# Conditioned multi-layer network with gated mixing, attention, Hyena and MLP

A Trainium2 kernel in raw Bass, and a series of changes to it. Each change is traced through the code, then its result is given.

The kernel keeps the activations `x` in SBUF and runs four mixers, a filter stage, attention, Hyena and two MLPs over them. Weights arrive in panels, are split into high and low parts by act and pool, and `mm3` forms each product from three matmuls into four `ps` banks, with the four-bank `psx` for sums, transposes and scores. Every instruction issued through `emit` raises a counter and returns a `Mark`; engines wait on marks, often under names such as `rel0` or `relx1` that release a buffer. `norm` counts its per-tile work on separate `norm_act`, `norm_dve` and `norm_pool` counters. `loop` traces a body once dry to learn its increments, then emits a hardware loop, with `carry` naming what the first trip must wait for.

## The inputs

The reference program's inputs, by name, type and shape:

~~~text
x: float32 [1, 512, 1024]
norm_gain: float32 [4, 1024]
a_w_in: float32 [2, 1024, 6144]
a_v_gain: float32 [2, 2048]
a_w_s: float32 [2, 8, 128, 128]
a_b_s: float32 [2, 8, 128]
a_w_out: float32 [2, 2048, 1024]
b_w_in: float32 [1, 1024, 10240]
b_q_gain: float32 [1, 3, 128]
b_k_gain: float32 [1, 3, 128]
b_w_out: float32 [1, 1024, 1024]
c_w_in: float32 [1, 1024, 4096]
c_w_grp: float32 [1, 4, 512, 512]
c_scale: float32 [1, 2048]
c_w_out: float32 [1, 2048, 1024]
c_2: float32 [1, 1024]
ctx_2: float32 [1, 256, 1024]
c_ctx_2: float32 [1024]
w_mod_2: float32 [2, 1024, 6144]
b_mod_2: float32 [2, 6144]
norm_mix_pre_2: float32 [2, 1024]
norm_mix_post_2: float32 [2, 1024]
norm_mlp_pre_2: float32 [2, 1024]
norm_mlp_post_2: float32 [2, 1024]
w_mlp_in_2: float32 [2, 1024, 4096]
w_mlp_out_2: float32 [2, 4096, 1024]
attn_w_qkv_2: float32 [1, 1024, 3072]
attn_w_out_2: float32 [1, 1024, 1024]
attn_lambda_2: float32 [1, 4, 64]
attn_subln_2: float32 [1, 128]
hy_w_in_2: float32 [1, 1024, 3072]
hy_b_in_2: float32 [1, 3072]
hy_w_short_2: float32 [1, 3, 3072]
hy_b_short_2: float32 [1, 3072]
hy_filt_w1_2: float32 [1, 33, 64]
hy_filt_b1_2: float32 [1, 64]
hy_filt_w2_2: float32 [1, 2, 64, 64]
hy_filt_b2_2: float32 [1, 2, 64]
hy_filt_freq_2: float32 [1, 64]
hy_filt_w_out_2: float32 [1, 64, 2048]
hy_bias_2: float32 [1, 1024]
hy_w_out_2: float32 [1, 1024, 1024]
hy_b_out_2: float32 [1, 1024]
cv_w_pw1_2: float32 [0, 1024, 2048]
cv_b_pw1_2: float32 [0, 2048]
cv_w_dw_2: float32 [0, 31, 1024]
cv_b_dw_2: float32 [0, 1024]
cv_ln_g_2: float32 [0, 1024]
cv_ln_b_2: float32 [0, 1024]
cv_w_pw2_2: float32 [0, 1024, 1024]
cv_b_pw2_2: float32 [0, 1024]
~~~

## The kernel

This version passes the check below. Parts that the changes do not touch are left out, as marked.

~~~python
from contextlib import ExitStack
import numpy as np
import concourse.bass as bass
from concourse import mybir
F32 = mybir.dt.float32
F32R = mybir.dt.float32r
BF16 = mybir.dt.bfloat16
ALU = mybir.AluOpType
ACT = mybir.ActivationFunctionType
AX = mybir.AxisListType
P = 128
S = 512
D = 1024
KD = D // P
TT = S // P
CTX = 256
CT = CTX // P
AW = 2 * D
DFF = 4 * D
NEG = -1e30
EPS = 1e-6
LAM_INIT = 0.8 - 0.6 * float(np.exp(-0.3 * 0))
CREDIT = 4096
# ... lines 24 to 33 left out
class Program:
# ... lines 35 to 51 left out
    def dma_counter(self, name):
        self.ctr[name] = Counter(self.sem(name), 16)
        return name
    def emit(self, e, fn, ctr=None, name=None):
        c = self.ctr[ctr or e]
        if not self.dry:
            self.put_waits(e)
            fn(self.eng[e]).then_inc(c.sem, c.step)
        c.const += c.step
        m = Mark(c, c.const, tuple(self.loops))
        if name:
            self.name(name, m)
        return m
# ... lines 65 to 68 left out
    def name(self, name, m):
        self.names[name] = m
        if self.dry and self.drytab is not None:
            self.drytab[name] = (m.ctr, m.const - self.drystart[m.ctr])
        elif self.loops:
            self.loops[-1].seen.add(name)
# ... lines 75 to 95 left out
    def wait(self, e, *marks):
        if self.dry:
            return
        for m in marks:
            if isinstance(m, str):
                m = self.last(m)
            if m is not None:
                self.asked[e].append((m.ctr, self.value(m), (m.levels, m.const - m.back)))
# ... lines 104 to 116 left out
    def loop(self, n, body, carry=()):
        for e, *names in carry:
            self.wait(e, *[x for x in names if x in self.names])
            if self.loops:
                self.pin(e)
        ctrs = list(self.ctr.values())
        saved_names, saved_tab, saved_start = dict(self.names), self.drytab, (self.drystart if self.dry else None)
        start = {c: c.const for c in ctrs}
        self.dry += 1
        self.drytab, self.drystart = {}, start
        body(0)
        table = self.drytab
        per = {c: c.const - start[c] for c in ctrs}
        self.dry -= 1
        self.drytab, self.drystart = saved_tab, saved_start
        if self.dry:
            for c in ctrs:
                c.const = start[c] + per[c] * n
            for k, (c, rel) in table.items():
                self.drytab[k] = (c, start[c] + per[c] * (n - 1) + rel - self.drystart[c])
            return
        for c in ctrs:
            c.const = start[c]
        self.names = saved_names
        for e in self.eng:
            self.put_waits(e)
        with self.nc.Fori(0, n) as i:
            self.loops.append(Loop(i, n, per, start, table))
            body(i)
            for e in self.eng:
                self.put_waits(e)
            self.loops.pop()
        for c in ctrs:
            c.const = start[c] + per[c] * n
        if self.loops:
            self.loops[-1].seen.update(table)
    def A(self, fn, *waits, name=None):
        self.wait("act", *waits)
        return self.emit("act", fn, name=name)
    def pin(self, e):
        if not self.dry:
            self.put_waits(e)
            self.eng[e].sem_inc(self.pins, 1)
# ... lines 160 to 167 left out
    def V(self, fn, *waits, name=None):
        self.wait("dve", *waits)
        return self.emit("dve", fn, name=name)
    def G(self, fn, *waits, name=None):
        self.wait("pool", *waits)
        return self.emit("pool", fn, name=name)
    def T(self, fn, *waits, name=None):
        self.wait("pe", *waits)
        return self.emit("pe", fn, name=name)
PACKS = [
# ... lines 178 to 191 left out
def build(nc, I, out):
    ctx = ExitStack()
    with ctx:
        def sem(name):
            return ctx.enter_context(nc.semaphore(name))
        def sb(name, shape, dt=F32, st=ctx):
            return st.enter_context(nc.sbuf_tensor(name, shape, dt))
# ... lines 199 to 210 left out
        NCOL = sum(r for pk in PACKS for _, r in pk)
        PK = sb("PK", [P, NCOL])
        mod = sb("mod", [P, 112])
        GC = sb("GC", [P, 2, 5, KD])
# ... lines 215 to 221 left out
        ps = [ctx.enter_context(nc.psum_tensor(f"ps{b}", [P, S], F32)) for b in range(4)]
        psx = ctx.enter_context(nc.psum_tensor("psx", [P, 4, S], F32))
        kspec = nc.dram_tensor("kspec", (2, TT, P, D), F32).ap()
# ... lines 225 to 285 left out
        def split_panel(s):
            c = pr.ctr[raw[s]]
            pr.wait("act", Mark(c, c.const, tuple(pr.loops), back=-16), "pe_slot%d" % s)
            mh = pr.emit("act", lambda e: e.activation(Wh[:, s, :], Wr[:, s, :], ACT.Copy), ctr="hi")
            pr.wait("pool", mh)
            pr.emit("pool", lambda e: e.tensor_tensor(Wl[:, s, :], Wr[:, s, :], Wh[:, s, :].bitcast(F32), ALU.subtract), ctr="lo")
        def panel(src, tiles, epis, more=True, pre=None, mid=None):
            s = load_panel(src)
            if more:
                split_panel(1 - s)
            if pre:
                pre()
            pr.wait("pe", split_done(0))
            for n, (tile, epi) in enumerate(zip(tiles, epis)):
                m = tile(s)
                if n == len(tiles) - 1:
                    pr.name("pe_slot%d" % s, m)
                epi(m)
                if mid and n == 0:
                    mid()
        def mm3(o, ah, al, bh, bl, first, last):
            pr.raw("pe", lambda e: e.matmul(o, ah, bh, start=first, stop=False))
            pr.raw("pe", lambda e: e.matmul(o, ah, bl, start=False, stop=False))
            return lambda e: e.matmul(o, al, bh, start=False, stop=last)
        def wpart(W, s, k, c0, c1, kt=KD):
            return W[:, s, :].rearrange("p (k n) -> p k n", k=kt)[:, k, c0:c1]
        def tile_F(n, hi, lo, bank, ready=None, kt=KD, cols=S, width=None):
            def go(s):
                pr.wait("pe", "rel%d" % bank)
                m = None
                for k in range(kt):
                    if ready:
                        pr.wait("pe", ready(k))
                    f = mm3(ps[bank][:, 0:cols], wpart(Wh, s, k, n * P, n * P + P, kt), wpart(Wl, s, k, n * P, n * P + P, kt),
                            hi[:, k, :], lo[:, k, :], k == 0, k == kt - 1)
                    if k < kt - 1:
                        pr.raw("pe", f)
                    else:
                        m = pr.emit("pe", f)
                return m
            return go
        def tile_T(pair, hi, lo, bank, ready=None):
            def go(s):
                pr.wait("pe", "rel%d" % bank)
                m = None
                for j, t in enumerate(pair):
                    for k in range(KD):
                        if ready:
                            pr.wait("pe", ready(k))
                        f = mm3(ps[bank][:, j * 256:(j + 1) * 256], hi[:, k, t * P:(t + 1) * P], lo[:, k, t * P:(t + 1) * P],
                                wpart(Wh, s, k, 0, 256), wpart(Wl, s, k, 0, 256), k == 0, k == KD - 1)
                        if k < KD - 1 or t != pair[-1]:
                            pr.raw("pe", f)
                        else:
                            m = pr.emit("pe", f)
                return m
            return go
        CARRY = [("pe", "rel0", "rel1", "rel2", "rel3"), ("act", "pe_slot0", "pe_slot1")]
        def ksrc(w, k0, n0):
            return w.rearrange("(k p) n -> p k n", p=P)[:, bass.ds(k0, KD), bass.ds(n0, 256)]
        def now(e):
            c = pr.ctr[e]
            return Mark(c, c.const, tuple(pr.loops))
        def new_phase(*more):
            for e in ("act", "dve", "pe", "pool") + more:
                pr.wait(e, now("act"), now("dve"), now("pe"), now("pool"), now("norm_act"), now("norm_dve"), now("norm_pool"))
        def rms_sum(src, o, *waits, cols=S, name=None):
            pr.wait("pe", *waits)
            for t in range(cols // P):
# ... lines 355 to 357 left out
                else:
                    return T(fn, name=name)
        def square_sum(k, *waits, cols=S):
            return T(lambda e: e.matmul(psx[:, 2, 0:cols], ones[:], sq[:, k % 2, 0:cols], start=(k == 0), stop=(k == KD - 1)),
                     *waits, name="sqr%d" % (k % 2))
        def rms_inverse(m, n_feat, o, r=0, cols=S):
            n = cols // P
            m = A(lambda e: e.activation(rc[:, r, 0:n], o[:, 0:n], ACT.Sqrt, bias=eps[:, 0:1], scale=1.0 / n_feat),
                  m, "rc%d" % r)
            return V(lambda e: e.reciprocal(rc[:, r, 0:n], rc[:, r, 0:n]), m)
        def rms_spread(m, o, *waits, r=0, cols=S):
            pr.wait("pe", m, *waits)
            for t in range(cols // P):
# ... lines 371 to 390 left out
        split_panel(0)
        pr.wait("pe", m_x, m_id, "ones")
        for k in range(KD):
            b = k % 4
# ... lines 395 to 403 left out
        pr.wait("pe", m_c)
        off = 0
        for n, pk in enumerate(PACKS):
            r = sum(c for _, c in pk)
            m = T(lambda e: e.transpose(psx[:, 0, off:off + r], rows[0:r, n, :], ident[0:r, 0:r]))
            off += r
        m = V(lambda e: e.tensor_copy(PK[:], psx[:, 0, 0:NCOL]), m, name="PK")
        pr.name("relx0", m)
        m = A(lambda e: e.activation(sc2[:, :, 0], PK[:, col["c_2"]:col["c_2"] + KD], ACT.Silu), "PK")
        m_sc = A(lambda e: e.activation(sc2[:, :, 1], PK[:, col["c_ctx_2"]:col["c_ctx_2"] + KD], ACT.Silu), name="sc2")
        def norm(gain, bias=None, srcx=x, hi=Ah, lo=Al, free="pe_all", cols=S, tag="h", summed=None):
            def on(e, fn, *waits):
                pr.wait(e, *waits)
                return pr.emit(e, fn, ctr="norm_" + e)
            if summed is None:
                m = rms_inverse(rms_sum(acc, psx[:, 2, :], "acc", "relx2", cols=cols, name="acc_read"), D, psx[:, 2, :], cols=cols)
                pr.name("relx2", m)
                m = rms_spread(m, psx[:, 3, :], "relx3", cols=cols)
                r, free_r = psx[:, 3, 0:cols], "relx3"
            else:
                r, free_r = rs[:, 0, 0:cols], "rsr0"
                m = A(lambda e: e.activation(r, psx[:, 2, 0:cols], ACT.Sqrt, bias=eps[:, 0:1], scale=1.0 / D), summed, free_r, name="relx2")
                m = V(lambda e: e.reciprocal(r, r), m)
            for e in ("act", "dve", "pool"):
                pr.wait(e, free)
            pend = []
            def fin(k, mh):
                t, h = tmp[:, k % 4, 0:cols], hi[:, k, :].bitcast(F32)
                m = on("pool" if k % 2 else "dve", lambda e: e.tensor_tensor(lo[:, k, :], t, h, ALU.subtract), mh)
                pr.name("%s%d" % (tag, k), m)
                pr.name("tmp%d" % (k % 4), m)
            for k in range(KD):
                t = tmp[:, k % 4, 0:cols]
                mt = on("dve", lambda e: e.scalar_tensor_tensor(t, srcx[:, k, :], gain(k), r, ALU.mult, ALU.mult), m, "tmp%d" % (k % 4))
                if k == KD - 1:
                    pr.name(free_r, mt)
                if bias:
                    on("act", lambda e: e.activation(hi[:, k, :], t, ACT.Identity, bias=bias(k)), mt)
                    mh = on("act", lambda e: e.activation(t, t, ACT.Identity, bias=bias(k)))
                else:
                    mh = on("act", lambda e: e.activation(hi[:, k, :], t, ACT.Copy), mt)
                pend.append((k, mh))
                if len(pend) > 1:
                    fin(*pend.pop(0))
            while pend:
                fin(*pend.pop(0))
        def y_ready(k):
            return "y%d" % k
        def h_ready(k):
            return "h%d" % k
        def out_product(w, k0, final, hi=Yh, lo=Yl, last_panels=False):
            if final:
                m0 = V(lambda e: e.memset(acc[:], 0.0), "acc_read", name="accw")
            def body(i, last=False):
                def epi(b):
                    def go(m):
                        n = i * 4 + b
                        mx = V(lambda e: e.tensor_tensor(x[:, bass.ds(n, 1), :], x[:, bass.ds(n, 1), :],
                                                         ps[b][:].rearrange("p (a n) -> p a n", a=1), ALU.add),
                               m, name="rel%d" % b)
                        if final:
                            ms = Ad(lambda e: e.activation(sq[:, b % 2, :].rearrange("p (a n) -> p a n", a=1),
                                                           x[:, bass.ds(n, 1), :], ACT.Square), mx, "sqr%d" % (b % 2))
                            V(lambda e: e.tensor_tensor(acc[:], acc[:], sq[:, b % 2, :], ALU.add), ms, "accw", name="accw")
                            pr.name("sqr%d" % (b % 2), pr.names["accw"])
                    return go
# ... lines 470 to 478 left out
        pr.dma_counter("modw1")
        def mod_load(layer, nb, kp):
            src = I["w_mod_2"][layer].rearrange("(k p) n -> p k n", p=P)[:, 2 * kp:2 * kp + 2, bass.ds(nb * 512, 512)]
            pr.wait("act", "modr%d" % (kp % 2))
            pr.emit("act", lambda e: e.dma_start(modw[:, kp % 2, :, :], src), ctr="modw%d" % (kp % 2), name="modl%d" % (kp % 2))
        def mod_use(kp, accs):
            for r in range(2):
                k = 2 * kp + r
                for who, t, nm in accs:
                    w = modw[:, kp % 2, r, :]
                    if k == 0:
                        m = V(lambda e: e.tensor_scalar(t, w, sc2[:, k, who:who + 1], None, ALU.mult), "modl0", "sc2", nm, name=nm)
                    else:
                        m = V(lambda e: e.scalar_tensor_tensor(t, w, sc2[:, k, who:who + 1], t, ALU.mult, ALU.add),
                              "modl%d" % (kp % 2), nm, name=nm)
            pr.name("modr%d" % (kp % 2), m)
        def mod_sum(nb, accs):
            pr.wait("pe", *[nm for _, _, nm in accs])
            pr.pin("pe")
            for who, t, nm in accs:
                for r in range(4):
                    m = T(lambda e: e.matmul(psx[:, 1, bass.ds(nb * 4 + (64 * who + r), 1)], t[:, r * P:(r + 1) * P], ones[:, 0:1],
                                             start=True, stop=True))
                pr.name(nm, m)
            pr.name("modsum", m)
        pr.dma_counter("lda")
        def mixer_a(layer, j, summed=None, load_ahead=None):
            win, wout = I["a_w_in"][j], I["a_w_out"][j]
            wsr = vst[:].rearrange("p a n -> p (a n)").rearrange("p (g n) -> p g n", g=8)
            new_phase()
            m_ws = pr.emit("act", lambda e: e.dma_start(wsr, I["a_w_s"][j].rearrange("g i j -> i g j")), ctr="lda")
            m_ws = pr.emit("act", lambda e: e.dma_start(bA[:].rearrange("p g n -> p (g n)"),
                                                        I["a_b_s"][j].rearrange("g i -> (g i)").partition_broadcast(P)), ctr="lda")
            norm(lambda k: pc("norm_gain", layer * KD + k), free="h_free", summed=summed)
            m_cm = G(lambda e: e.affine_select(out=wsr, in_=wsr, compare_op=ALU.is_ge, fill=0.0, base=0,
                                               pattern=[[0, 8], [-1, P]], channel_multiplier=1), m_ws)
            V(lambda e: e.memset(ssA[:, 0:4], 0.0), name="ssA")
            pr.wait("pe", "sc2", "relx1")
            pr.wait("dve", m_ws)
            def v_body(i):
                def epi(q, pair, b):
                    def go(m):
                        for jj, t in enumerate(pair):
                            A(lambda e: e.activation(sq[:, jj, 0:256], ps[b][:, jj * 256:(jj + 1) * 256], ACT.Square,
                                                     accum_out=ssA[:, 4 + 4 * q + t:5 + 4 * q + t]),
                              m, "ssr%d" % q, "sqa%d" % jj, name="sqa%d" % jj)
                        for jj, t in enumerate(pair):
                            mv = V(lambda e: e.tensor_scalar(vA[:, t, bass.ds(i * 512 + q * 256, 256)],
                                                             ps[b][:, jj * 256:(jj + 1) * 256], 1.0, None, ALU.mult), "sqa1")
                        pr.name("rel%d" % b, mv)
                        if b % 2:
                            V(lambda e: e.tensor_tensor(ssA[:, 0:4], ssA[:, 0:4], ssA[:, 4 + 4 * q:8 + 4 * q], ALU.add),
                              "sqa1", "ssA", name="ssA")
                            pr.name("ssr%d" % q, pr.names["ssA"])
                    return go
                accs = [(0, macc[:], "mac0")] + ([(1, szA[:, 0, :], "mac1")] if j == 0 else [])
                def use(q):
                    mod_use(2 * q, accs)
                    mod_use(2 * q + 1, accs)
                for q in range(2):
                    panel(ksrc(win, 0, AW + i * 512 + q * 256),
                          [tile_T((0, 1), Ah, Al, 2 * q, h_ready), tile_T((2, 3), Ah, Al, 2 * q + 1, h_ready)],
                          [epi(q, (0, 1), 2 * q), epi(q, (2, 3), 2 * q + 1)],
                          pre=lambda: (mod_load(j, i, 2 * q), mod_load(j, i, 2 * q + 1), q and use(q)),
                          mid=lambda: q or use(q))
                mod_sum(i, accs)
            carry_mod = [("act", "modr0", "modr1"), ("dve", "mac0", "mac1")]
            pr.loop(4, v_body, carry=CARRY + carry_mod + [("act", "ssr0", "ssr1", "sqa0", "sqa1"), ("dve", "ssA")])
            pr.wait("pe", m_cm)
            for g in range(8):
                b = 2 + g // 4
                pr.wait("pe", "relx%d" % b)
                m = T(lambda e: e.transpose(psx[:, b, (g % 4) * P:(g % 4) * P + P], wsr[:, g, :], ident[:]))
                if g % 4 == 3:
                    m = V(lambda e: e.tensor_copy(wsT[:, g - 3:g + 1, :].rearrange("p g n -> p (g n)"), psx[:, b, :]), m,
# ... lines 554 to 559 left out
            for half in range(2):
                def body(i):
                    def epi_z(f):
                        def go(m):
                            A(lambda e: e.activation(szA[:, f, :], ps[f][:], ACT.Silu), m, "szr%d" % f, name="rel%d" % f)
                        return go
                    def epi_u(f):
                        def go(m):
                            pr.name("ut%d" % f, m)
                        return go
# ... lines 570 to 579 left out
                    for f in range(2):
                        pr.wait("pe", "vsw%d" % f, "relx%d" % (2 * f))
                        pr.pin("pe")
                        for t in range(TT):
                            fn = lambda e: e.matmul(psx[:, 2 * f, t * P:(t + 1) * P], vst[:, f, t * P:(t + 1) * P],
                                                    wsT[:, bass.ds(q, 1), :].rearrange("p a n -> p (a n)"), start=True, stop=True)
                            if t < TT - 1:
                                pr.raw("pe", fn)
                            else:
                                T(fn, name="vst%d" % f)
                    m_mix = [pr.names["vst0"], pr.names["vst1"]]
                    panel(ksrc(win, 0, q * 256), [tile_F(0, Ah, Al, 2), tile_F(1, Ah, Al, 3)], [epi_u(0), epi_u(1)],
                          pre=lambda: (mod_load(j, q + 4, 2), mod_load(j, q + 4, 3)),
                          mid=lambda: (mod_use(2, accs), mod_use(3, accs)))
                    mod_sum(q + 4, accs)
                    pend = []
                    for f in range(2):
                        gcol = PK[:, bass.ds(col["a_v_gain"] + j * 16 + q * 2 + f, 1)]
                        bb = bA[:, bass.ds(q, 1), :].to_broadcast([P, TT, P])
                        y = tmp[:, f, :]
                        y3 = y.rearrange("p (t n) -> p t n", t=TT)
                        m = V(lambda e: e.scalar_tensor_tensor(y3, psx[:, 2 * f, :].rearrange("p (t n) -> p t n", t=TT), gcol, bb,
                                                               ALU.mult, ALU.add), m_mix[f], "tmp%d" % f, name="relx%d" % (2 * f))
                        m = V(lambda e: e.tensor_tensor(y, y, szA[:, f, :], ALU.mult), m, "rel%d" % f, name="szr%d" % f)
                        m = V(lambda e: e.tensor_tensor(y, y, ps[2 + f][:], ALU.mult), m, "ut%d" % f, name="rel%d" % (2 + f))
                        mh = Ad(lambda e: e.activation(Yh[:, bass.ds(i * 2 + f, 1), :], y.rearrange("p (a n) -> p a n", a=1), ACT.Copy), m)
                        pend.append((f, mh))
                    for f, mh in pend:
# ... lines 608 to 612 left out
                pr.loop(4, body, carry=CARRY + carry_mod + [("act", "szr0", "szr1"), ("dve", "vst0", "vst1", "tmp0", "tmp1"),
                                                            ("pe", "relx0", "relx2")])
                for k in range(KD):
                    pr.name("y%d" % k, now("dve"))
                pr.name("h_free", now("pe"))
                if half and load_ahead:
                    load_ahead()
                out_product(wout, half * KD, half == 1)
            bc = col["b_mod_2"] + 48 * j
            V(lambda e: e.tensor_tensor(mod[:, 48 * j:48 * j + 48], psx[:, 1, 0:48], PK[:, bc:bc + 48], ALU.add), "modsum", name="relx1")
            if j == 0:
                V(lambda e: e.tensor_tensor(mod[:, 96:112], psx[:, 1, 64:80], PK[:, bc:bc + 16], ALU.add), name="relx1")
        def split_tile(src, m, k, hi=None, lo=None, dyn=False, slot=None, name=None):
            hi = Yh if hi is None else hi
            lo = Yl if lo is None else lo
            s3 = src.rearrange("p (a n) -> p a n", a=1)
            mh = (Ad if dyn else A)(lambda e: e.activation(hi[:, bass.ds(k, 1), :], s3, ACT.Copy), m)
            m = V(lambda e: e.tensor_tensor(lo[:, bass.ds(k, 1), :], s3, hi[:, bass.ds(k, 1), :].bitcast(F32), ALU.subtract), mh)
            if slot:
                pr.name(slot, m)
            if name:
# ... lines 634 to 645 left out
        NB = [min(2, j + 1) + 2 * (j + 1) for j in range(TT)]
        MOFF = [sum(NB[:j]) * P for j in range(TT)]
        def blocks(j):
            return [(0, t) for t in range(max(0, j - 1), j + 1)] + [(g, t) for g in (1, 2) for t in range(j + 1)]
        def mixer_b():
            win, wout = I["b_w_in"][0], I["b_w_out"][0]
            new_phase()
            HM = 27 * P // 2
# ... lines 654 to 663 left out
            def body(i):
                cnt = [0]
                pend = []
                def flush():
                    while pend:
                        pend.pop(0)()
                def epi_qk(dst, gain, b):
                    def go(m):
                        flush()
# ... lines 673 to 697 left out
                    def go(m):
                        A(lambda e: e.activation(sq[:, f, :], ps[b][:], ACT.Silu), m, "sqr%d" % f, name="rel%d" % b)
                        pr.name("z%d" % f, pr.names["rel%d" % b])
# ... lines 701 to 716 left out
                def scores(hh, j):
                    W, u, v = NB[j] * P, j % 2, j
                    po = 0 if u == 0 else 1024
                    pr.wait("pe", *qk_done, "relx0", "relx1", "relx2")
                    runs = []
                    for pos, (g, t) in enumerate(blocks(j)):
# ... lines 723 to 746 left out
                def flip(n):
# ... lines 748 to 750 left out
                    tb, nm = turn[n % 3]
                    pr.wait("pe", done[u][0], nm)
                    for r in range(w):
                        m = T(lambda e: e.transpose(tb[:, r * P:(r + 1) * P], PB[:, po + r * P:po + (r + 1) * P], ident[:]))
# ... lines 755 to 808 left out
        def mixer_c():
# ... lines 810 to 817 left out
            for g in range(4):
# ... lines 819 to 835 left out
                    def go(m):
                        A(lambda e: e.activation(szC[:, n, :], ps[b][:], ACT.Silu), m, "szr%d" % n, name="rel%d" % b)
                        pr.name("z%d" % n, pr.names["rel%d" % b])
# ... lines 839 to 856 left out
                if g % 2:
                    out_product(wout, (g // 2) * KD, g == 3)
        def product_to_yt(w, k0, bias=None, add=False, squares=False, loops=True, more=True):
            if squares:
                V(lambda e: e.memset(acc[:], 0.0), "acc_read", name="accw")
            def body(i, more=True):
                def epi(b):
                    def go(m):
                        n = i * 4 + b
                        p3 = ps[b][:].rearrange("p (a n) -> p a n", a=1)
                        if add:
                            mx = V(lambda e: e.tensor_tensor(yt[:, bass.ds(n, 1), :], yt[:, bass.ds(n, 1), :], p3, ALU.add), m, "ytw", name="rel%d" % b)
                        elif bias:
                            mx = V(lambda e: e.tensor_scalar(yt[:, bass.ds(n, 1), :], p3, PK[:, bass.ds(col[bias] + n, 1)], None, ALU.add),
                                   m, name="rel%d" % b)
                        else:
                            mx = V(lambda e: e.tensor_scalar(yt[:, bass.ds(n, 1), :], p3, 1.0, None, ALU.mult), m, name="rel%d" % b)
                        if squares:
                            ms = Ad(lambda e: e.activation(sq[:, b % 2, :].rearrange("p (a n) -> p a n", a=1), yt[:, bass.ds(n, 1), :],
                                                           ACT.Square), mx, "sqr%d" % (b % 2))
                            V(lambda e: e.tensor_tensor(acc[:], acc[:], sq[:, b % 2, :], ALU.add), ms, "accw", name="accw")
                            pr.name("sqr%d" % (b % 2), pr.names["accw"])
                    return go
# ... lines 880 to 890 left out
            pr.name("y_free", now("pe"))
        def post(l, which, last=False, zero=False):
            m = rms_inverse(rms_sum(acc, psx[:, 3, :], "acc", "relx3", name="acc_read"), D, psx[:, 3, :])
            m = rms_spread(m, psx[:, 3, :])
            pr.wait("pool", now("act"))
            ms, mp = None, None
            for k in range(KD):
                t = tmp[:, k % 4, :]
                mt = V(lambda e: e.scalar_tensor_tensor(t, yt[:, k, :], GC[:, l, which, k:k + 1], psx[:, 3, :], ALU.mult, ALU.mult),
                       m, "tmp%d" % (k % 4))
                mx = (G if k % 2 else V)(lambda e: e.tensor_tensor(x[:, k, :], x[:, k, :], t, ALU.add), mt, name="tmp%d" % (k % 4))
                pr.name("xw%d" % k, mx)
                if zero:
                    pr.name("ytw", G(lambda e: e.memset(yt[:, k, :], 0.0), mt))
                if last:
                    continue
                ms = A(lambda e: e.activation(sq[:, k % 2, :], x[:, k, :], ACT.Square), mx, "sqr%d" % (k % 2))
                mp = square_sum(k, ms, "relx2")
            pr.name("relx3", mt)
            return mp
        def merged_gains():
            def mcol(l, c, who=0):
                o = 96 if who else 48 * l
                return mod[:, o + 8 * c:o + 8 * c + 8]
# ... lines 915 to 922 left out
            pr.wait("act", m)
        def shift(l, c, who=0):
            o = (96 if who else 48 * l) + 8 * c
            return lambda k: mod[:, o + k:o + k + 1]
# ... lines 927 to 935 left out
        def attention2():
# ... lines 937 to 951 left out
            def body(i):
                def epi_lat(dst, b):
                    def go(m):
                        m = A(lambda e: e.activation(dst, ps[b][:], ACT.Copy), m, "qk_free", name="rel%d" % b)
                        rope(dst, ropeD, m)
                    return go
                def epi_ctx(dst, b):
                    def go(m):
                        V(lambda e: e.tensor_copy(dst, ps[b][:, 0:CTX]), m, "qk_free", name="rel%d" % b)
                    return go
                def epi_v(t0, c0, b):
                    def go(m):
                        V(lambda e: e.tensor_copy(VD[:, t0:t0 + 2, c0:c0 + 256], ps[b][:].rearrange("p (t n) -> p t n", t=2)),
                          m, "qk_free", name="rel%d" % b)
# ... lines 966 to 982 left out
                NK = S + CTX
# ... lines 984 to 1061 left out
                while left:
                    left = left()
                pr.name("qk_free", now("pe"))
            pr.loop(2, body, carry=CARRY + [("act", "qk_free", "y_free", "tmp0", "tmp2", "sqr0", "sqr1", "acch", "p1", "pd0", "pd1"),
                                            ("dve", "qk_free", "y_free", "tmp1", "tmp3"),
                                            ("pe", "relx0", "relx1", "relx2", "relx3")])
            for k in range(KD):
                pr.name("y%d" % k, now("dve"))
            pr.name("h_free", now("pe"))
            pr.name("rsr0", pr.last("p1"))
            pr.name("rsr1", pr.last("p1"))
            new_phase()
            product_to_yt(wout, 0, squares=True)
            return post(0, 1, zero=True)
        def mlp(l, summed, last=False):
            norm(lambda k: GC[:, l, 2, k:k + 1], shift(l, 3), free="h_free", summed=summed)
            win, wout = I["w_mlp_in_2"][l], I["w_mlp_out_2"][l]
            def quarter(iq, more=True, squares=False):
                def inner(i):
                    def epi(b):
                        def go(m):
                            m = A(lambda e: e.activation(tmp[:, b, :], ps[b][:], ACT.Relu), m, "tmp%d" % b, name="rel%d" % b)
                            m = V(lambda e: e.tensor_tensor(tmp[:, b, :], tmp[:, b, :], tmp[:, b, :], ALU.mult), m)
                            pr.wait("act", "y_free")
                            pr.wait("dve", "y_free")
                            split_tile(tmp[:, b, :], m, i * 4 + b, dyn=True, slot="tmp%d" % b, name="yb%d" % b)
                        return go
                    for j in range(2):
                        panel(ksrc(win, 0, iq * D + i * 512 + j * 256), [tile_F(0, Ah, Al, 2 * j, h_ready), tile_F(1, Ah, Al, 2 * j + 1, h_ready)],
                              [epi(2 * j), epi(2 * j + 1)])
                pr.loop(2, inner, carry=CARRY + [("act", "tmp0", "tmp1", "tmp2", "tmp3")])
# ... lines 1093 to 1105 left out
        TWO_PI = 2.0 * float(np.pi)
# ... lines 1107 to 1109 left out
        MAGIC = 1.5 * 2.0 ** 23
        PI_IN = float(np.nextafter(np.float32(np.pi), np.float32(0)))
        def load_filters():
            pr.wait("act", "h_free")
            ld = [(zF[:], I["k_z"]), (w1F[:], I["hy_filt_w1_2"][0]), (w2F[:], I["hy_filt_w2_2"][0].rearrange("a i j -> i a j")),
                  (woF[:], I["hy_filt_w_out_2"][0]), (colF[0:64, 0:1], I["hy_filt_b1_2"][0].rearrange("(p a) -> p a", a=1)),
# ... lines 1116 to 1123 left out
            pr.name("filters_in", ml)
        def context_tiles(ks):
            cst = QD[:].rearrange("p (t a) n -> p t (a n)", t=CT)
            pr.wait("pe", "attention_in")
            for k in ks:
                b = k % 2
                pr.wait("pe", "rel%d" % b)
                for t in range(CT):
                    m = T(lambda e: e.transpose(ps[b][:, t * P:(t + 1) * P], cst[:, t, k * P:(k + 1) * P], ident[:]))
                m = V(lambda e: e.tensor_copy(xctx[:, k, :], ps[b][:, 0:CTX]), m, name="rel%d" % b)
                ms = A(lambda e: e.activation(sq[:, b, 0:CTX], xctx[:, k, :], ACT.Square), m, "sqr%d" % b)
                m = square_sum(k, ms, "relx2", cols=CTX)
            return m
        def filters():
# ... lines 1138 to 1143 left out
            for j in range(3):
# ... lines 1145 to 1149 left out
                m = V(lambda e: e.tensor_scalar(k, a, 1.0 / TWO_PI, MAGIC, ALU.mult, ALU.add), m)
                m = V(lambda e: e.tensor_scalar(k, k, MAGIC, None, ALU.subtract), m)
                for c in (C1, C2, C3):
                    m = V(lambda e: e.scalar_tensor_tensor(a, k, -c, a, ALU.mult, ALU.add), m)
                m = V(lambda e: e.tensor_scalar(a, a, -PI_IN, PI_IN, ALU.max, ALU.min), m)
                m = A(lambda e: e.activation(hdF[:, j % 2, :], a, ACT.Sin), m, name="tmp0")
                summed = context_tiles(range(3 * j, min(3 * j + 3, KD)))
            hd = hdF[:, 0, :]
            norm(lambda k: GC[:, 0, 4, k:k + 1], shift(0, 0, 1), xctx, Uh, Ul, free="relx3", cols=CTX, tag="u", summed=summed)
            for e in ("act", "dve"):
                pr.wait(e, now("norm_act"), now("norm_dve"), now("norm_pool"))
            for half in range(2):
                c0 = half * 512
                for t in range(TT):
                    pr.wait("pe", m, "relx0", "relx1")
                    pr.raw("pe", lambda e: e.matmul(psx[:, 0, :], hd[:, t * P:(t + 1) * P], woF[:, c0:c0 + 512], start=True, stop=True))
                    mp = T(lambda e: e.matmul(psx[:, 1, :], hd[:, t * P:(t + 1) * P], woF[:, D + c0:D + c0 + 512], start=True, stop=True))
                    md = A(lambda e: e.activation(tmp[:, 0, :], dlF[:, c0:c0 + 512], ACT.Exp, scale=colF[:, 4 + t:5 + t]), now("dve"), now("act"))
                    m1 = V(lambda e: e.tensor_tensor(tmp[:, 1, :], psx[:, 0, :], tmp[:, 0, :], ALU.mult), mp, md, now("dve"), "hs_free", name="relx0")
                    if t == 0:
                        m2 = V(lambda e: e.scalar_tensor_tensor(tmp[:, 2, :], psx[:, 1, :], colF[:, 8:9], tmp[:, 0, :], ALU.mult, ALU.mult), name="relx1")
                    else:
                        m2 = V(lambda e: e.tensor_tensor(tmp[:, 2, :], psx[:, 1, :], tmp[:, 0, :], ALU.mult), name="relx1")
                    V(lambda e: e.tensor_tensor(hsF[:, t, :], tmp[:, 1, :], tmp[:, 2, :], ALU.add), m2)
                    mh = V(lambda e: e.tensor_tensor(hdiffF[:, t, :], tmp[:, 1, :], tmp[:, 2, :], ALU.subtract), m2)
                for fi in range(TT):
                    for w, src in ((0, hsF), (1, hdiffF)):
                        pr.wait("pe", mh, "relx%d" % (2 + w))
                        for k in range(TT):
                            fn = lambda e: e.matmul(psx[:, 2 + w, :], tabF[:, w, k, fi * P:(fi + 1) * P], src[:, k, :], start=(k == 0), stop=(k == TT - 1))
# ... lines 1180 to 1190 left out
        def hyena(summed):
# ... lines 1192 to 1205 left out
                    def epi(part, f, b):
                        def go(m):
                            n = i * 4 + jj * 2 + f
                            r = b % 2
                            pcol = lambda name, o: PK[:, bass.ds(col[name] + o + n, 1)]
                            m = Ad(lambda e: e.activation(uH[:, r, 1:S + 1], ps[b][:], ACT.Identity, bias=pcol("hy_b_in_2", part * KD)),
                                   m, "uhr%d" % r, name="rel%d" % b)
                            t = tmp[:, f if part == 1 else 2 + f, :]
                            tn = "tmp%d" % (f if part == 1 else 2 + f)
                            taps = [pcol("hy_w_short_2", tap * 3 * KD + part * KD) for tap in range(3)]
                            m = V(lambda e: e.tensor_scalar(t, uH[:, r, 1:S + 1], taps[1], pcol("hy_b_short_2", part * KD), ALU.mult, ALU.add), m, tn)
                            m = V(lambda e: e.scalar_tensor_tensor(t, uH[:, r, 0:S], taps[0], t, ALU.mult, ALU.add), m)
                            last = t if part else x0H[:, bass.ds(n, 1), :].rearrange("p a n -> p (a n)")
                            m = V(lambda e: e.scalar_tensor_tensor(last, uH[:, r, 2:S + 2], taps[2], t, ALU.mult, ALU.add), m, name="uhr%d" % r)
                            if part == 0:
                                pr.name(tn, m)
                            if part == 2:
                                m = V(lambda e: e.tensor_tensor(wH[:, bass.ds(n, 1), :].rearrange("p a n -> p (a n)"), tmp[:, f, :], t, ALU.mult),
                                      m, name="tmp%d" % f)
                                pr.name("tmp%d" % (2 + f), m)
                        return go
# ... lines 1227 to 1235 left out
            for half, (spectra, m_k) in enumerate(((kS0, m_k0), (kS, m_k1))):
# ... lines 1237 to 1244 left out
                for fi in range(TT):
                    bc, bs = 2 * (fi % 2), 2 * (fi % 2) + 1
                    for w, b in ((0, bc), (1, bs)):
                        pr.wait("pe", "rel%d" % b)
                        for k in range(TT):
                            fn = lambda e: e.matmul(ps[b][:], tabH[:, w, k, fi * P:(fi + 1) * P], wtH[:, k, :], start=(k == 0), stop=(k == TT - 1))
                            if k < TT - 1:
                                pr.raw("pe", fn)
                            else:
                                m = T(fn)
                    yr, yi, kc, ks = yS[:, 0, fi, :], yS[:, 1, fi, :], spectra[:, 0, fi, :], spectra[:, 1, fi, :]
                    a, t = V(lambda e: e.tensor_tensor(yr, ps[bc][:], kc, ALU.mult), m, "ys_free"), None
                    a = V(lambda e: e.tensor_tensor(tmp[:, 0, :], ps[bs][:], ks, ALU.mult), "tmp0")
                    b1 = V(lambda e: e.tensor_tensor(yi, ps[bc][:], ks, ALU.mult), name="rel%d" % bc)
                    b2 = V(lambda e: e.tensor_tensor(tmp[:, 1, :], ps[bs][:], kc, ALU.mult), "tmp1", name="rel%d" % bs)
                    V(lambda e: e.tensor_tensor(yr, yr, tmp[:, 0, :], ALU.subtract), a, name="tmp0")
                    my = V(lambda e: e.tensor_tensor(yi, yi, tmp[:, 1, :], ALU.add), b2, name="tmp1")
                pr.name("wt_free", now("pe"))
                for n in range(4):
                    g = 4 * half + n
                    b = n
                    pr.wait("pe", my, "rel%d" % b)
                    for w in range(2):
# ... lines 1268 to 1272 left out
                                m = T(fn)
                    t = tmp[:, 2 + n % 2, :]
                    tn = "tmp%d" % (2 + n % 2)
                    m = V(lambda e: e.scalar_tensor_tensor(t, wH[:, g, :], pc("hy_bias_2", g), ps[b][:], ALU.mult, ALU.add), m, tn, name="rel%d" % b)
                    m = V(lambda e: e.tensor_tensor(t, t, x0H[:, g, :], ALU.mult), m)
                    split_tile(t, m, g, slot=tn, name="y%d" % g)
                pr.name("ys_free", now("pe"))
            new_phase()
            product_to_yt(wout, 0, bias="hy_b_out_2", squares=True)
            return post(1, 1, zero=True)
        mixer_a(0, 0, summed0)
        mixer_b()
        mixer_c()
        mixer_a(3, 1, load_ahead=load_filters)
        filters()
        summed = attention2()
        summed = mlp(0, summed)
        summed = hyena(summed)
        mlp(1, summed, last=True)
        new_phase()
        pr.dma_counter("out")
# ... lines 1294 to 1304 left out
_INS = ["x", "norm_gain", "a_w_in", "a_v_gain", "a_w_s", "a_b_s", "a_w_out", "b_w_in", "b_q_gain", "b_k_gain", "b_w_out",
# ... lines 1306 to 1310 left out
def shape_constants():
# ... lines 1312 to 1322 left out
    for p in (np.repeat(np.arange(S // 64), 64), np.tile(np.arange(64), S // 64)):
# ... lines 1324 to 1350 left out
def kernel(**inputs):
# ... lines 1352 to 1357 left out
    for name, a in given.items():
        arrays[f"in_{name}_dram"] = a
        aps[name] = nc.dram_tensor(f"in_{name}_dram", a.shape, mybir.dt.from_np(a.dtype), kind="ExternalInput").ap()
    out = nc.dram_tensor("out_0_dram", (1, S, D), F32, kind="ExternalOutput").ap()
# ... lines 1362 to 1365 left out
~~~

## The check

Each version is built for the chip and then run in the instruction-level simulator with its race detector on. The run must end, and the outputs must be finite and agree with the reference within bounds. A version can fail by a data race (a PSUM bank conflict among them), a semaphore race, a deadlock, NaN or inf, wrong values, a read of memory that it has not written, or a refusal by the build. The simulator fills memory that was never written with NaN and refuses most reads of bytes that still belong to an earlier tile.

## Change 1, to the kernel above

~~~diff
--- before.py
+++ after.py
@@ -1156,8 +1156,8 @@
                 summed = context_tiles(range(3 * j, min(3 * j + 3, KD)))
             hd = hdF[:, 0, :]
             norm(lambda k: GC[:, 0, 4, k:k + 1], shift(0, 0, 1), xctx, Uh, Ul, free="relx3", cols=CTX, tag="u", summed=summed)
-            for e in ("act", "dve"):
-                pr.wait(e, now("norm_act"), now("norm_dve"), now("norm_pool"))
+            pr.wait("act", now("pool"))
+            pr.wait("dve", now("pool"), now("act"))
             for half in range(2):
                 c0 = half * 512
                 for t in range(TT):
@@ -1279,7 +1279,7 @@
                 pr.name("ys_free", now("pe"))
             new_phase()
             product_to_yt(wout, 0, bias="hy_b_out_2", squares=True)
-            return post(1, 1, zero=True)
+            return post(1, 1)
         mixer_a(0, 0, summed0)
         mixer_b()
         mixer_c()
~~~

In `filters`, the waits on the three `norm_*` counters become waits on `now("pool")` and, for dve, `now("act")`, and `hyena` now calls `post` without `zero=True`. Two things are to be checked: whether the writes of `tmp` after `norm` in `filters` come after all of that `norm`'s reads of `tmp`, and whether `yt` holds zeros when `mlp(1)` first adds to it.

`norm` issues its tile work through `on`, which counts it on `norm_act`, `norm_dve` and `norm_pool`. With KD = 8, `fin` sends tiles 1, 3, 5 and 7 to pool, and tile 5 reads `tmp[:, 1, 0:cols]`. On dve, the `scalar_tensor_tensor` of tile 5 waits for `tmp1` from `fin(1)`, and that of tile 7 for `tmp3` from `fin(3)`. dve has thus seen two of the four `norm_pool` increments.

`now("pool")` marks the main pool counter, on which `norm` emits nothing, so it gives no order against `fin(5)`. `m1` then writes `tmp[:, 1, :]`. Its marks `mp`, `md` and `now("dve")` count pe, act and dve work, none of which waited for the third `norm_pool` increment. Pool may still be reading the slot: a data race.

`post` clears `yt` only under `if zero:`, so after `hyena` it holds the biased product, and the `add` branch in `mlp(1)` would start from that. This second fault comes later, because `filters()` runs before `hyena(summed)`.

Verdict: it fails with a data race.

Result: the version failed with a data race.

~~~text
RaceCondition: Single-core race (core 0)
WRITE(tmp) without proper synchronization with prior op READ(tmp) which is Pool instruction #211, but this WRITE is only synchronized with Pool instructions through #210.
Prior Instruction I-10833 :  PL TensorTensor wait:S[norm_act]>=44 out=[dt.float32r@Ul_set+1280:[[2048, 128], [1, 256]]] in=[dt.float32@tmp_set+512:[[2048, 128], [1, 256]], dt.float32@Uh_set+1280:[[2048, 128], [1, 256]]] op=AluOpType.subtract  update:S[norm_pool]++1
Current Instruction I-10856 : DVE TensorTensor wait:S[done_dve]>=5285 out=[dt.float32@tmp_set+512:[[2048, 128], [1, 512]]] in=[dt.float32@psx_set:[[2048, 128], [1, 512]], dt.float32@tmp_set:[[2048, 128], [1, 512]]] op=AluOpType.mult  update:S[done_dve]++1
~~~

## Change 2, to the kernel above

~~~diff
--- before.py
+++ after.py
@@ -493,17 +493,20 @@
                               "modl%d" % (kp % 2), nm, name=nm)
             pr.name("modr%d" % (kp % 2), m)
         def mod_sum(nb, accs):
-            pr.wait("pe", *[nm for _, _, nm in accs])
-            pr.pin("pe")
             for who, t, nm in accs:
-                for r in range(4):
-                    m = T(lambda e: e.matmul(psx[:, 1, bass.ds(nb * 4 + (64 * who + r), 1)], t[:, r * P:(r + 1) * P], ones[:, 0:1],
-                                             start=True, stop=True))
+                m = T(lambda e: e.matmul(psx[:, 1, :], ones[:], t, start=True, stop=True), nm, "relx1")
+                t3 = t.rearrange("p (r n) -> p r n", r=4)
+                m = V(lambda e: e.tensor_tensor(t3, psx[:, 1, :].rearrange("p (r n) -> p r n", r=4),
+                                                ident[:].rearrange("p (a n) -> p a n", a=1).to_broadcast([P, 4, P]), ALU.mult),
+                      m, name="relx1")
+                m = V(lambda e: e.tensor_reduce(mod[:, bass.ds(nb * 4 + (96 * who + 48 * (1 - who) * layer_of[0]), 4)], t3, AX.X, ALU.add), m)
                 pr.name(nm, m)
             pr.name("modsum", m)
+        layer_of = [0]
         pr.dma_counter("lda")
         def mixer_a(layer, j, summed=None, load_ahead=None):
             win, wout = I["a_w_in"][j], I["a_w_out"][j]
+            layer_of[0] = j
             wsr = vst[:].rearrange("p a n -> p (a n)").rearrange("p (g n) -> p g n", g=8)
             new_phase()
             m_ws = pr.emit("act", lambda e: e.dma_start(wsr, I["a_w_s"][j].rearrange("g i j -> i g j")), ctr="lda")
@@ -532,15 +535,12 @@
                             pr.name("ssr%d" % q, pr.names["ssA"])
                     return go
                 accs = [(0, macc[:], "mac0")] + ([(1, szA[:, 0, :], "mac1")] if j == 0 else [])
-                def use(q):
-                    mod_use(2 * q, accs)
-                    mod_use(2 * q + 1, accs)
                 for q in range(2):
                     panel(ksrc(win, 0, AW + i * 512 + q * 256),
                           [tile_T((0, 1), Ah, Al, 2 * q, h_ready), tile_T((2, 3), Ah, Al, 2 * q + 1, h_ready)],
                           [epi(q, (0, 1), 2 * q), epi(q, (2, 3), 2 * q + 1)],
-                          pre=lambda: (mod_load(j, i, 2 * q), mod_load(j, i, 2 * q + 1), q and use(q)),
-                          mid=lambda: q or use(q))
+                          pre=lambda: (mod_load(j, i, 2 * q), mod_load(j, i, 2 * q + 1)),
+                          mid=lambda: (mod_use(2 * q, accs), mod_use(2 * q + 1, accs)))
                 mod_sum(i, accs)
             carry_mod = [("act", "modr0", "modr1"), ("dve", "mac0", "mac1")]
             pr.loop(4, v_body, carry=CARRY + carry_mod + [("act", "ssr0", "ssr1", "sqa0", "sqa1"), ("dve", "ssA")])
@@ -619,9 +619,9 @@
                     load_ahead()
                 out_product(wout, half * KD, half == 1)
             bc = col["b_mod_2"] + 48 * j
-            V(lambda e: e.tensor_tensor(mod[:, 48 * j:48 * j + 48], psx[:, 1, 0:48], PK[:, bc:bc + 48], ALU.add), "modsum", name="relx1")
+            V(lambda e: e.tensor_tensor(mod[:, 48 * j:48 * j + 48], mod[:, 48 * j:48 * j + 48], PK[:, bc:bc + 48], ALU.add), "modsum")
             if j == 0:
-                V(lambda e: e.tensor_tensor(mod[:, 96:112], psx[:, 1, 64:80], PK[:, bc:bc + 16], ALU.add), name="relx1")
+                V(lambda e: e.tensor_tensor(mod[:, 96:112], mod[:, 96:112], PK[:, bc:bc + 16], ALU.add))
         def split_tile(src, m, k, hi=None, lo=None, dyn=False, slot=None, name=None):
             hi = Yh if hi is None else hi
             lo = Yl if lo is None else lo
~~~

`mod_sum` now sums each accumulator with one full-width `ones` matmul, masks it with `ident` and reduces it into `mod`, and the second `mod_use` pair moves to `mid`. Two things are to be checked: whether each matmul into `psx[:, 1, :]` follows the last read of that bank under `relx1`, and whether each `tensor_reduce` writes the `mod` columns that the closing adds read.

In `mod_sum`, `T` waits for `nm` and `"relx1"`. The dve multiply that reads `psx[:, 1, :]` waits for that matmul and is named `relx1`. For `who` 1 the matmul therefore follows the `who` 0 multiply of the same call. For `who` 0, `nm` is the mark of the last `mod_use` operation on `macc` in this trip, a dve count higher than any multiply of an earlier call; reaching it requires all earlier dve increments. The bank is read out before each overwrite, in the second loop's first trip too, and `new_phase()` on entry to `mixer_a` puts pe behind the bank's users in earlier mixers.

The matmul puts column sums on every partition, and `ident` keeps column p of each 128-wide block on partition p, so the reduce yields four columns. For `who` 0, `nb` runs 0 to 3 in `v_body` and 4 to 11 as `q + 4`: 48 columns from `48 * layer_of[0]`, with `layer_of[0] = j` set on entry. For `who` 1, four calls fill 96 to 111.

The closing adds read `48 * j` to `48 * j + 48` and `96:112`. The first waits for `"modsum"`, the last reduce, whose dve count includes all the others, and the second follows it on dve.

Verdict: it passes the check.

Result: the version passed the check.

## Change 3, on top of change 2

~~~diff
--- before.py
+++ after.py
@@ -1156,8 +1156,8 @@
                 summed = context_tiles(range(3 * j, min(3 * j + 3, KD)))
             hd = hdF[:, 0, :]
             norm(lambda k: GC[:, 0, 4, k:k + 1], shift(0, 0, 1), xctx, Uh, Ul, free="relx3", cols=CTX, tag="u", summed=summed)
-            for e in ("act", "dve"):
-                pr.wait(e, now("norm_act"), now("norm_dve"), now("norm_pool"))
+            pr.wait("act", now("pool"))
+            pr.wait("dve", now("pool"), now("act"))
             for half in range(2):
                 c0 = half * 512
                 for t in range(TT):
~~~

In `filters`, the act and dve waits on `norm_act`, `norm_dve` and `norm_pool` are replaced by waits on `now("pool")` and, for dve, also `now("act")`. Two things are to be checked: whether the `Exp` write of `tmp[:, 0, :]` is ordered after `fin`'s last read of that slot, and whether the dve write of `tmp[:, 1, :]` is ordered after the pool subtraction that reads it.

Tiles 0 and 4 of `norm` use slot 0 of `tmp`, and `fin(4)` reads it on dve as the ninth of twelve `norm_dve` increments. The `scalar_tensor_tensor` of tile 7 is the eleventh, and act's first activation for tile 7 waits for it. The Trainium skill's page on TensorE calls ACT strict FIFO, so `Exp`, issued later on act, writes `tmp[:, 0, :]` after that read. This place holds without the edited lines.

Slot 1 serves tiles 1 and 5, and odd tiles go to pool under `norm_pool`. dve waits for `tmp1` before tile 5, which covers `fin(1)`, and for `tmp3` before tile 7, which covers `fin(3)`. Nothing in `norm` makes dve wait for `fin(5)`, the third increment.

The new `now("pool")` names the main pool counter, and `norm` adds nothing to it. `now("act")`, `md`, `mp` and `now("dve")` do not reach the third increment either, since act and pe never waited for it. `m1` writes all of `tmp[:, 1, :]` while pool's subtraction for tile 5 may still read its first 256 columns: a data race.

Verdict: it fails with a data race.

Result: the version failed with a data race.

~~~text
RaceCondition: Single-core race (core 0)
WRITE(tmp) without proper synchronization with prior op READ(tmp) which is Pool instruction #211, but this WRITE is only synchronized with Pool instructions through #210.
Prior Instruction I-10737 :  PL TensorTensor wait:S[norm_act]>=44 out=[dt.float32r@Ul_set+1280:[[2048, 128], [1, 256]]] in=[dt.float32@tmp_set+512:[[2048, 128], [1, 256]], dt.float32@Uh_set+1280:[[2048, 128], [1, 256]]] op=AluOpType.subtract  update:S[norm_pool]++1
Current Instruction I-10762 : DVE TensorTensor wait:S[done_dve]>=5341 out=[dt.float32@tmp_set+512:[[2048, 128], [1, 512]]] in=[dt.float32@psx_set:[[2048, 128], [1, 512]], dt.float32@tmp_set:[[2048, 128], [1, 512]]] op=AluOpType.mult  update:S[done_dve]++1
~~~

## Change 4, to the kernel above

~~~diff
--- before.py
+++ after.py
@@ -429,19 +429,19 @@
             pend = []
             def fin(k, mh):
                 t, h = tmp[:, k % 4, 0:cols], hi[:, k, :].bitcast(F32)
-                m = on("pool" if k % 2 else "dve", lambda e: e.tensor_tensor(lo[:, k, :], t, h, ALU.subtract), mh)
+                m = (G if k % 2 else V)(lambda e: e.tensor_tensor(lo[:, k, :], t, h, ALU.subtract), mh)
                 pr.name("%s%d" % (tag, k), m)
                 pr.name("tmp%d" % (k % 4), m)
             for k in range(KD):
                 t = tmp[:, k % 4, 0:cols]
-                mt = on("dve", lambda e: e.scalar_tensor_tensor(t, srcx[:, k, :], gain(k), r, ALU.mult, ALU.mult), m, "tmp%d" % (k % 4))
+                mt = V(lambda e: e.scalar_tensor_tensor(t, srcx[:, k, :], gain(k), psx[:, 3, 0:cols], ALU.mult, ALU.mult), m, "tmp%d" % (k % 4))
                 if k == KD - 1:
-                    pr.name(free_r, mt)
+                    pr.name("relx3", mt)
                 if bias:
-                    on("act", lambda e: e.activation(hi[:, k, :], t, ACT.Identity, bias=bias(k)), mt)
-                    mh = on("act", lambda e: e.activation(t, t, ACT.Identity, bias=bias(k)))
+                    A(lambda e: e.activation(hi[:, k, :], t, ACT.Identity, bias=bias(k)), mt)
+                    mh = A(lambda e: e.activation(t, t, ACT.Identity, bias=bias(k)))
                 else:
-                    mh = on("act", lambda e: e.activation(hi[:, k, :], t, ACT.Copy), mt)
+                    mh = A(lambda e: e.activation(hi[:, k, :], t, ACT.Copy), mt)
                 pend.append((k, mh))
                 if len(pend) > 1:
                     fin(*pend.pop(0))
~~~

Inside `norm`, the per-tile work moves from the `norm_*` counters to the engines' main counters, and the scale is read from `psx[:, 3, 0:cols]` and released as `relx3`. Two things are to be checked: whether `psx[:, 3, 0:cols]` holds the inverse RMS when `summed` is given, and whether the waits after `norm` in `filters` cover its pool reads of `tmp`.

When `summed` is given, `norm` takes the `else` branch: `r` is `rs[:, 0, 0:cols]`, act's `Sqrt` writes it from `psx[:, 2, 0:cols]`, and dve takes the reciprocal in place. Within `norm`, only the `summed is None` branch calls `rms_spread` into `psx[:, 3, :]`. The edited `scalar_tensor_tensor` reads `psx[:, 3, 0:cols]` in both cases.

The first caller is `mixer_a(0, 0, summed0)`, which passes `summed0` on. Before it, the printed `PACKS` transposes fill bank 0 of `psx`, and `square_sum` writes bank 2. The transposes of `wsr` that reach bank 3 through `b = 2 + g // 4` stand after `norm` and `v_body`. The first tile of this `norm` therefore scales `x` by a bank never written, while the inverse RMS lies unused in `rs`.

In `filters`, the waits still name `norm_act`, `norm_dve` and `norm_pool`, but the pool subtractions now count on the main pool counter. `fin(5)` reading `tmp[:, 1, 0:cols]` is left unordered against `m1`. That second fault comes later, since `filters()` follows every mixer.

Verdict: it reads memory that it has not written, or goes out of bounds.

Result: the version read memory that it had not written, or went out of bounds.

~~~text
RuntimeError: Attempt to read data for psum tensor psx (id: 5) accessed memory that's uninitialized
~~~

## Change 5, on top of change 2

~~~diff
--- before.py
+++ after.py
@@ -492,21 +492,20 @@
                         m = V(lambda e: e.scalar_tensor_tensor(t, w, sc2[:, k, who:who + 1], t, ALU.mult, ALU.add),
                               "modl%d" % (kp % 2), nm, name=nm)
             pr.name("modr%d" % (kp % 2), m)
-        def mod_sum(nb, accs):
+        def mod_sum(layer, nb, accs):
             for who, t, nm in accs:
+                c = 96 if who else 48 * layer
                 m = T(lambda e: e.matmul(psx[:, 1, :], ones[:], t, start=True, stop=True), nm, "relx1")
                 t3 = t.rearrange("p (r n) -> p r n", r=4)
                 m = V(lambda e: e.tensor_tensor(t3, psx[:, 1, :].rearrange("p (r n) -> p r n", r=4),
                                                 ident[:].rearrange("p (a n) -> p a n", a=1).to_broadcast([P, 4, P]), ALU.mult),
                       m, name="relx1")
-                m = V(lambda e: e.tensor_reduce(mod[:, bass.ds(nb * 4 + (96 * who + 48 * (1 - who) * layer_of[0]), 4)], t3, AX.X, ALU.add), m)
+                m = V(lambda e: e.tensor_reduce(mod[:, bass.ds(nb * 4 + c, 4)], t3, AX.X, ALU.add), m)
                 pr.name(nm, m)
             pr.name("modsum", m)
-        layer_of = [0]
         pr.dma_counter("lda")
         def mixer_a(layer, j, summed=None, load_ahead=None):
             win, wout = I["a_w_in"][j], I["a_w_out"][j]
-            layer_of[0] = j
             wsr = vst[:].rearrange("p a n -> p (a n)").rearrange("p (g n) -> p g n", g=8)
             new_phase()
             m_ws = pr.emit("act", lambda e: e.dma_start(wsr, I["a_w_s"][j].rearrange("g i j -> i g j")), ctr="lda")
@@ -541,7 +540,7 @@
                           [epi(q, (0, 1), 2 * q), epi(q, (2, 3), 2 * q + 1)],
                           pre=lambda: (mod_load(j, i, 2 * q), mod_load(j, i, 2 * q + 1)),
                           mid=lambda: (mod_use(2 * q, accs), mod_use(2 * q + 1, accs)))
-                mod_sum(i, accs)
+                mod_sum(j, i, accs)
             carry_mod = [("act", "modr0", "modr1"), ("dve", "mac0", "mac1")]
             pr.loop(4, v_body, carry=CARRY + carry_mod + [("act", "ssr0", "ssr1", "sqa0", "sqa1"), ("dve", "ssA")])
             pr.wait("pe", m_cm)
@@ -591,7 +590,7 @@
                     panel(ksrc(win, 0, q * 256), [tile_F(0, Ah, Al, 2), tile_F(1, Ah, Al, 3)], [epi_u(0), epi_u(1)],
                           pre=lambda: (mod_load(j, q + 4, 2), mod_load(j, q + 4, 3)),
                           mid=lambda: (mod_use(2, accs), mod_use(3, accs)))
-                    mod_sum(q + 4, accs)
+                    mod_sum(j, q + 4, accs)
                     pend = []
                     for f in range(2):
                         gcol = PK[:, bass.ds(col["a_v_gain"] + j * 16 + q * 2 + f, 1)]
@@ -1072,10 +1071,11 @@
             pr.name("rsr1", pr.last("p1"))
             new_phase()
             product_to_yt(wout, 0, squares=True)
-            return post(0, 1, zero=True)
+            return post(0, 1)
         def mlp(l, summed, last=False):
             norm(lambda k: GC[:, l, 2, k:k + 1], shift(l, 3), free="h_free", summed=summed)
             win, wout = I["w_mlp_in_2"][l], I["w_mlp_out_2"][l]
+            V(lambda e: e.memset(yt[:], 0.0), name="ytw")
             def quarter(iq, more=True, squares=False):
                 def inner(i):
                     def epi(b):
~~~

`mod_sum` takes the layer as an argument instead of reading `layer_of`, `attention2` calls `post` without `zero=True`, and `mlp` clears `yt` with one dve memset. Two things are to be checked: whether that memset is ordered against every earlier access of `yt` on both calls of `mlp`, and whether each call of `mod_sum` writes the `mod` columns that the closing adds read.

The memset follows `norm` on dve. `norm`'s `reciprocal` waits for `Sqrt`, which waits for `summed`, the last `square_sum` of `post`. That chain runs back through `ms` and `mx` to the `mt` of tile 7, whose dve count includes all eight reads of `yt`. Act's earlier `Square` reads are each awaited by a dve add into `acc`. This orders the memset in `mlp(0)`.

Before `mlp(1)`, `post(1, 1, zero=True)` also clears `yt` on pool. In `norm`, the dve operation of tile 5 waits for `tmp1`, set by `fin(1)`, which pool issues after those clears. The Trainium skill's "GPSIMD Engine Reference" says that each core finishes its share before the next instruction and that completion needs all eight cores, so the clears are done. The `add` branch waits for `"ytw"`, now the memset.

In `mod_sum`, `c` is `48 * layer` or 96. Both calls pass `j`, and `nb` spans 0 to 11, giving columns 0 to 47 or 48 to 95; `who` 1 gives 96 to 111. The closing adds read those ranges after `"modsum"`.

Verdict: it passes the check.

Result: the version passed the check.
